# Moves the Strassen operand forms from the Vector engine to GpSimd and the spatial-gating normalisation to the Scalar engine, with a sign adjustment in the product sums

A Trainium2 kernel in raw Bass, reviewed for correctness before it was run.

## The reference

~~~python
import jax, jax.numpy as jnp
from jax import lax
import numpy as np
D_MODEL = 1024
BATCH = 1
SEQ = 1024
DEPTH = 2
CHUNK = 64
BRANCH_WIDTH = D_MODEL // 2
N_BRANCHES = 4
HEAD_DIM = 64
N_Q_HEADS = BRANCH_WIDTH // HEAD_DIM
N_KV_HEADS = 2
Q_PER_KV = N_Q_HEADS // N_KV_HEADS
KV_WIDTH = N_KV_HEADS * HEAD_DIM
WINDOW = 128
WINDOW_CHUNKS = WINDOW // CHUNK
ROPE_THETA = 10000.0
POOL_WINDOWS = (2, 4, 8, 16)
N_POOL_GROUPS = len(POOL_WINDOWS)
POOL_GROUP = BRANCH_WIDTH // N_POOL_GROUPS
SGU_CHUNK = 128
N_SGU_GROUPS = 4
SGU_GROUP = BRANCH_WIDTH // N_SGU_GROUPS
CONV_WIDTH = 31
EPS = 1e-6
_SIZES = (
    BRANCH_WIDTH, KV_WIDTH, KV_WIDTH, BRANCH_WIDTH,
    BRANCH_WIDTH, BRANCH_WIDTH,
    BRANCH_WIDTH, BRANCH_WIDTH, BRANCH_WIDTH,
    BRANCH_WIDTH, BRANCH_WIDTH, BRANCH_WIDTH,
    N_BRANCHES * D_MODEL,
)
IN_WIDTH = int(sum(_SIZES))
SPLIT_POINTS = tuple(int(v) for v in np.cumsum(_SIZES)[:-1])
kernel_name = "hybrid_parallel_gated_streaming_block"
def rms_norm(x, g):
    xf = x.astype(jnp.float32)
    y = xf * lax.rsqrt(jnp.mean(xf * xf, axis=-1, keepdims=True) + EPS)
    return (y * g.astype(jnp.float32)).astype(x.dtype)
def layer_norm(x, g, b):
    xf = x.astype(jnp.float32)
    mu = jnp.mean(xf, axis=-1, keepdims=True)
    xc = xf - mu
    y = xc * lax.rsqrt(jnp.mean(xc * xc, axis=-1, keepdims=True) + EPS)
    return (y * g.astype(jnp.float32) + b.astype(jnp.float32)).astype(x.dtype)
def rope_tables(seq):
    pos = jnp.arange(seq, dtype=jnp.float32)
    inv = 1.0 / (ROPE_THETA ** (jnp.arange(0, HEAD_DIM, 2, dtype=jnp.float32) / HEAD_DIM))
    ang = pos[:, None] * inv[None, :]
    return jnp.cos(ang), jnp.sin(ang)
def apply_rope(x, cos, sin):
    xf = x.astype(jnp.float32)
    x1, x2 = jnp.split(xf, 2, axis=-1)
    c = cos[None, :, None, :]
    s = sin[None, :, None, :]
    return jnp.concatenate([x1 * c - x2 * s, x2 * c + x1 * s], axis=-1).astype(x.dtype)
def window_attention(q, k, v, sinks):
    B, S = q.shape[0], q.shape[1]
    nc = S // CHUNK
    qb = q.reshape(B, nc, CHUNK, N_KV_HEADS, Q_PER_KV, HEAD_DIM)
    pad = ((0, 0), ((WINDOW_CHUNKS - 1) * CHUNK, 0), (0, 0), (0, 0))
    kp = jnp.pad(k, pad).reshape(B, nc + WINDOW_CHUNKS - 1, CHUNK, N_KV_HEADS, HEAD_DIM)
    vp = jnp.pad(v, pad).reshape(B, nc + WINDOW_CHUNKS - 1, CHUNK, N_KV_HEADS, HEAD_DIM)
    kb = jnp.concatenate([kp[:, i:i + nc] for i in range(WINDOW_CHUNKS)], axis=2)
    vb = jnp.concatenate([vp[:, i:i + nc] for i in range(WINDOW_CHUNKS)], axis=2)
    scale = HEAD_DIM ** -0.5
    s = jnp.einsum('bcqhgd,bckhd->bchgqk', qb, kb,
                   preferred_element_type=jnp.float32) * scale
    key_chunk = (jnp.arange(nc)[:, None] - (WINDOW_CHUNKS - 1)
                 + (jnp.arange(WINDOW) // CHUNK)[None, :])
    valid = key_chunk >= 0
    s = jnp.where(valid[None, :, None, None, None, :], s, -jnp.inf)
    sink = sinks.astype(jnp.float32).reshape(N_KV_HEADS, Q_PER_KV)[None, None, :, :, None, None]
    m = jnp.maximum(jnp.max(s, axis=-1, keepdims=True), sink)
    p = jnp.exp(s - m)
    p = p / (jnp.sum(p, axis=-1, keepdims=True) + jnp.exp(sink - m))
    o = jnp.einsum('bchgqk,bckhd->bcqhgd', p.astype(vb.dtype), vb)
    return o.reshape(B, S, N_Q_HEADS * HEAD_DIM)
def multiscale_pool(p, w_mix, scale):
    B, S, C = p.shape
    pf = p.astype(jnp.float32)
    cs = jnp.cumsum(pf, axis=1)
    t = jnp.arange(1, S + 1, dtype=jnp.float32)
    outs = []
    for gi, w in enumerate(POOL_WINDOWS):
        lo, hi = gi * POOL_GROUP, (gi + 1) * POOL_GROUP
        c = cs[..., lo:hi]
        lag = jnp.pad(c, ((0, 0), (w, 0), (0, 0)))[:, :S]
        mean = (c - lag) / jnp.minimum(t, float(w))[None, :, None]
        outs.append(mean - pf[..., lo:hi])
    pooled = jnp.stack(outs, axis=2).astype(p.dtype)
    mixed = jnp.einsum('bsgc,gcd->bsgd', pooled, w_mix).reshape(B, S, C)
    return mixed * scale
def spatial_gating(u, v, ln_g, ln_b, w_s, b_s):
    B, S, C = u.shape
    v = layer_norm(v, ln_g, ln_b)
    n = S // SGU_CHUNK
    vb = v.reshape(B, n, SGU_CHUNK, N_SGU_GROUPS, SGU_GROUP)
    blk = jnp.arange(SGU_CHUNK) // CHUNK
    mask = blk[None, :] <= blk[:, None]
    w = jnp.where(mask[None], w_s, jnp.zeros_like(w_s))
    mixed = jnp.einsum('gij,bnjgc->bnigc', w, vb) + b_s.T[None, None, :, :, None]
    return u * mixed.reshape(B, S, C)
def conformer_conv(a, b, conv_w, conv_b, ln_g, ln_b):
    h = a * jax.nn.sigmoid(b)
    C = h.shape[-1]
    h = lax.conv_general_dilated(h, conv_w[:, None, :].astype(h.dtype), window_strides=(1,),
                                 padding=[(CONV_WIDTH - 1, 0)],
                                 dimension_numbers=('NWC', 'WIO', 'NWC'),
                                 feature_group_count=C) + conv_b
    h = layer_norm(h, ln_g, ln_b)
    return jax.nn.silu(h)
def hybrid_layer(x, cos, sin, norm_g, w_in, q_norm_g, k_norm_g, attn_sinks, pool_mix, pool_scale,
                 sgu_ln_g, sgu_ln_b, sgu_w, sgu_b, conv_w, conv_b, conv_ln_g, conv_ln_b,
                 w_branch, w_out):
    B, S, D = x.shape
    h = rms_norm(x, norm_g)
    proj = h @ w_in
    (q, k, v, z_a, p_in, z_b, u, v_sgu, z_c, glu_a, glu_b, z_d,
     merge) = jnp.split(proj, SPLIT_POINTS, axis=-1)
    q = apply_rope(rms_norm(q.reshape(B, S, N_Q_HEADS, HEAD_DIM), q_norm_g), cos, sin)
    k = apply_rope(rms_norm(k.reshape(B, S, N_KV_HEADS, HEAD_DIM), k_norm_g), cos, sin)
    v = v.reshape(B, S, N_KV_HEADS, HEAD_DIM)
    o_a = window_attention(q, k, v, attn_sinks)
    o_b = multiscale_pool(p_in, pool_mix, pool_scale)
    o_c = spatial_gating(u, v_sgu, sgu_ln_g, sgu_ln_b, sgu_w, sgu_b)
    o_d = conformer_conv(glu_a, glu_b, conv_w, conv_b, conv_ln_g, conv_ln_b)
    branches = jnp.stack([o_a * jax.nn.silu(z_a), o_b * jax.nn.silu(z_b),
                          o_c * jax.nn.silu(z_c), o_d * jax.nn.silu(z_d)], axis=2)
    branch_out = jnp.einsum('bsnw,nwd->bsnd', branches, w_branch)
    gates = jax.nn.sigmoid(merge.reshape(B, S, N_BRANCHES, D))
    mixed = jnp.sum(gates * branch_out, axis=2)
    return x + mixed @ w_out
def setup_inputs(seed: int = 0) -> dict:
    key = jax.random.key(seed)
    ks = jax.random.split(key, 20)
    f32 = jnp.float32
    nrm = lambda k, shape, s: jax.random.normal(k, shape, f32) * s
    L, W = DEPTH, BRANCH_WIDTH
    return {
        "x": nrm(ks[0], (BATCH, SEQ, D_MODEL), 1.0),
        "norm_g": 1.0 + nrm(ks[1], (L, D_MODEL), 0.05),
        "w_in": nrm(ks[2], (L, D_MODEL, IN_WIDTH), D_MODEL ** -0.5),
        "q_norm_g": 1.0 + nrm(ks[3], (L, HEAD_DIM), 0.05),
        "k_norm_g": 1.0 + nrm(ks[4], (L, HEAD_DIM), 0.05),
        "attn_sinks": nrm(ks[5], (L, N_Q_HEADS), 0.5),
        "pool_mix": nrm(ks[6], (L, N_POOL_GROUPS, POOL_GROUP, POOL_GROUP), POOL_GROUP ** -0.5),
        "pool_scale": 1.0 + nrm(ks[7], (L, W), 0.1),
        "sgu_ln_g": 1.0 + nrm(ks[8], (L, W), 0.05),
        "sgu_ln_b": nrm(ks[9], (L, W), 0.02),
        "sgu_w": nrm(ks[10], (L, N_SGU_GROUPS, SGU_CHUNK, SGU_CHUNK), SGU_CHUNK ** -0.5),
        "sgu_b": 1.0 + nrm(ks[11], (L, N_SGU_GROUPS, SGU_CHUNK), 0.1),
        "conv_w": nrm(ks[12], (L, CONV_WIDTH, W), CONV_WIDTH ** -0.5),
        "conv_b": nrm(ks[13], (L, W), 0.02),
        "conv_ln_g": 1.0 + nrm(ks[14], (L, W), 0.05),
        "conv_ln_b": nrm(ks[15], (L, W), 0.02),
        "w_branch": nrm(ks[16], (L, N_BRANCHES, W, D_MODEL), W ** -0.5),
        "w_out": nrm(ks[17], (L, D_MODEL, D_MODEL), D_MODEL ** -0.5),
    }
def reference(x, norm_g, w_in, q_norm_g, k_norm_g, attn_sinks, pool_mix, pool_scale,
              sgu_ln_g, sgu_ln_b, sgu_w, sgu_b, conv_w, conv_b, conv_ln_g, conv_ln_b,
              w_branch, w_out):
    cos, sin = rope_tables(x.shape[1])
    h = x
    for l in range(DEPTH):
        h = hybrid_layer(h, cos, sin, norm_g[l], w_in[l], q_norm_g[l], k_norm_g[l], attn_sinks[l],
                         pool_mix[l], pool_scale[l], sgu_ln_g[l], sgu_ln_b[l], sgu_w[l], sgu_b[l],
                         conv_w[l], conv_b[l], conv_ln_g[l], conv_ln_b[l], w_branch[l], w_out[l])
    return h
_drawn_inputs = setup_inputs
def setup_inputs(seed=0):
    import zlib
    import numpy as np
    out = dict(_drawn_inputs(seed))
    spreads = {}
    factors = {'q_norm_g': 8.0,
     'k_norm_g': 8.0,
     'attn_sinks': 8.0,
     'sgu_ln_g': 3.358,
     'sgu_ln_b': 7.84,
     'conv_b': 5.627,
     'conv_ln_g': 3.896,
     'conv_ln_b': 8.0}
    for name, (base, spread) in spreads.items():
        noise = np.random.default_rng([zlib.crc32(name.encode()), seed]).standard_normal(out[name].shape)
        drawn = base * np.exp(spread * noise) if base else spread * noise
        out[name] = __import__('jax').numpy.asarray(drawn.astype(out[name].dtype))
    for name, factor in factors.items():
        out[name] = (out[name] * factor).astype(out[name].dtype)
    return out
~~~

## The kernel before

This version passed the check below.

Parts that the change does not touch are left out, as marked.

~~~python
from contextlib import ExitStack
import concourse.bass as bass
from concourse import mybir
from concourse.alu_op_type import AluOpType as ALU
F32 = mybir.dt.float32
F32R = mybir.dt.float32r
ACT = mybir.ActivationFunctionType
AX = mybir.AxisListType
P = 128
LAYERS = 2
D = 1024
SEQ = 1024
W = 512
HD = 64
CHUNK = 64
NCHUNK = SEQ // CHUNK
KT = D // P
WT = W // P
TT = SEQ // P
HALF = 512
TAPS = 31
PADC = TAPS + 1
SW = PADC + SEQ
POOL_W = (2, 4, 8, 16)
POOL_ORDER = (2, 3, 0, 1)
POOL_PAD = 16
PW = POOL_PAD + SEQ
EPS = 1e-6
SCALE = HD ** -0.5
NEG = -1e30
UK = 4
UW = UK * P
RAWS = 6
SLOTS = 4
WARMUP = 16
C_G = 0
C_CW = C_G + KT
C_CB = C_CW + WT * TAPS
C_CLG = C_CB + WT
C_CLB = C_CLG + WT
C_PS = C_CLB + WT
C_SG = C_PS + WT
C_SB = C_SG + WT
C_SINK = C_SB + WT
C_N = C_SINK + 8
R_BS, R_QK, R_N = 0, W, W + 2 * HD
MAXS, NMAX, SDIFF, PSUM_, ESINK, DEN, RDEN = range(7)
PLAIN = (("VS0", 8), ("VS1", 8), ("Q1", 8), ("KV1", 4), ("Q0", 8), ("KV0", 4))
STAGES = (("U", 2), ("ZC", 2), ("MC", 4), ("GLU", 4), ("ZA", 2), ("MA", 4), ("P", 2), ("ZB", 2), ("MB", 4),
          ("ZD", 2), ("MD", 4))
MERGES = ("MC", "MA", "MB", "MD")
GATES = ("ZC", "ZA", "ZB", "ZD")
PROD = ("p1", "p6", "p5", "p7", "p2", "p3", "p4")
BLOCKS = ("B11", "B12", "B22", "B21")
BANK_OF = {"p1": "a", "p6": "b", "p5": "c", "p7": "d", "p2": "a", "p3": "c", "p4": "d",
           "B11": "b", "B12": "a", "B22": "c", "B21": "d"}
TAKEN_BEFORE = {"p1": 0, "p6": 0, "p5": 0, "p7": 0, "p2": 1, "p3": 1, "p4": 1,
                "B11": 1, "B12": 2, "B22": 2, "B21": 2}
TAKES = {"U": (2, 2, 2, 2), "GLU": (2, 1, 3, 3), "P": (2, 1, 2, 2)}
TAKES.update({st: (3, 2, 3, 3) for st in MERGES}, **{st: (2, 2, 3, 3) for st in GATES})
SQUASHED = {"U": 0, "P": 0, "GLU": 1}
# ... lines 62 to 109 left out
UNIT, FORM, STEP, LAST, FREED, BANK, BANK_N, SQ, SQ_N, SUM, SUM_N = schedule()
UNITS, FORMS, STEPS = len(UNIT), len(FORM), len(STEP)
CONV_GLU, CONV_ZA, CONV_MA, CONV_P, CONV_ZB = 10, 6, 16, 6, 2
def hybrid_block(nc, x, wstream, cols, rows, sgu_wt, pool_mix, rope, ident_in, edge_in, out):
    ctx = ExitStack()
    with ctx:
# ... lines 116 to 125 left out
        def sem(name):
            return ctx.enter_context(nc.semaphore(name))
# ... lines 128 to 131 left out
        H_SLOT = {(0, 0): S_B11, (1, 0): S_B21, (0, 1): S_B12, (1, 1): S_B22}
        MIX_SLOT = {(0, 0): S_F5, (1, 0): S_F6, (0, 1): S_B12, (1, 1): S_F7}
        OPERAND = {"p1": S_B11, "p6": S_F6, "p5": S_F5, "p2": S_B21, "p7": S_F7, "p3": S_B22, "p4": S_F4}
# ... lines 135 to 143 left out
        XQ = {(0, 0): x11, (0, 1): x12, (1, 0): x21, (1, 1): x22}
# ... lines 145 to 172 left out
        sq = place("sq", [P, 2, HALF], F32, at_z + 4096)
        vs = place("vs", [P, TT, W], F32, at_t)
        krot = [place("krot0", [P, 4, P], F32, at_p), place("krot1", [P, 4, P], F32, at_t + 16384)]
        vt = place("vt", [P, TT, P], F32, at_s)
# ... lines 177 to 186 left out
        pt = [pt0, pt1, pt2, pt3]
        pool1 = place("pool1", [P, PW], F32, at_p + 4160)
        pool2 = place("pool2", [P, PW], F32, at_p + 8320)
        edge = place("edge", [P, WT, POOL_PAD], F32, at_p + 12480)
        ptmp = place("ptmp", [P, POOL_PAD], F32, at_p + 12736)
        csq = place("csq", [P, SEQ], F32, at_s)
        mx = [place(f"mx{d}", [P, SEQ], F32, at_z + 4096 * d) for d in range(5)]
        mx.append(place("mx5", [P, SEQ], F32, at_s))
        st = place("st", [P, 8, 8], F32)
        stq = place("stq", [P, 2, 32], F32)
        stv = place("stv", [P, TT, 6], F32)
        mv = place("mv", [P, TT, 2], F32)
        rstd = place("rstd", [P, 2, TT], F32)
        allp = place("allp", [P, LAYERS, C_N], F32)
        rms = place("rms", [P, TT // 2], F32)
        nsink = place("nsink", [P, 8], F32)
        epst = place("epst", [P, 1], F32)
        ones = place("ones", [P, P], F32)
        ident = place("ident", [P, P], F32)
        acc = ctx.enter_context(nc.psum_tensor("acc", [P, 2, SEQ], F32))
        aux = ctx.enter_context(nc.psum_tensor("aux", [P, 2, SEQ], F32))
        BANK_AP = dict(a=acc[:, 0, 0:HALF], b=acc[:, 0, HALF:SEQ], c=acc[:, 1, 0:HALF], d=acc[:, 1, HALF:SEQ])
        qd = nc.dram_tensor("qd", (TT, P, W), F32).ap()
        od = nc.dram_tensor("od", (TT, P, W), F32).ap()
        md = nc.dram_tensor("md", (KT, 2, P, HALF), F32).ap()
# ... lines 212 to 240 left out
        rms_spread = sem("rms_spread")
        h_scaled = sem("h_scaled")
        h_hi = sem("h_hi")
        h_ready = sem("h_ready")
        form_made = sem("form_made")
        form_hi = sem("form_hi")
        form_ready = sem("form_ready")
        row_summed = sem("row_summed")
        bias_made = sem("bias_made")
        vs_taken = sem("vs_taken")
        sgu_var = sem("sgu_var")
        sgu_root = sem("sgu_root")
        vs_ready = sem("vs_ready")
        sgu_mixed = sem("sgu_mixed")
        sgu_taken = sem("sgu_taken")
        squared = sem("squared")
        meansq = sem("meansq")
        meansq_root = sem("meansq_root")
        q_taken = sem("q_taken")
        kv_taken = sem("kv_taken")
        v_copied = sem("v_copied")
        roped = sem("roped")
        turned = sem("turned")
        turn_taken = sem("turn_taken")
        u_gated = sem("u_gated")
# ... lines 266 to 279 left out
        ob_ready = sem("ob_ready")
        conv_summed = sem("conv_summed")
        d_mean = sem("d_mean")
        d_centred = sem("d_centred")
        d_squared = sem("d_squared")
        d_sumsq = sem("d_sumsq")
        d_var = sem("d_var")
        d_root = sem("d_root")
        d_normed = sem("d_normed")
        d_act = sem("d_act")
        mix_hi = sem("mix_hi")
        mix_ready = sem("mix_ready")
        H_AT = {2: (0, 1), 3: (2, 3), 4: (4,), 5: (5,), 6: (6,), 7: (7,)}
        block = ctx.enter_context(nc.Block())
        def stepped(L, *key):
            return L * STEPS + STEP[key] + 1
        def split(L, *key):
            return L * FORMS + FORM[key] + 1
        def bank_n(L, bank, key, k=0):
            return L * BANK_N[bank] + BANK[key][bank] + k
        def squash_n(L, st, i, k):
            return L * SQ_N + SQ[st, i] + k
        def sum_n(L, st, i, k):
            return L * SUM_N + SUM[st, i] + k
        def gates_before(L, st):
            return (L * 4 + GATES.index(st)) * 8
        def first_gated(L, st):
            return (L * 4 + GATES.index(st)) * 2 + 2
        def adds_before(L, st):
            return L * 8 + {"MC": 0, "MA": 0, "MB": 4, "MD": 8}[st]
# ... lines 310 to 313 left out
        def merged_block(d, t):
            if d < 6:
                return mx[d][:, t * HALF:(t + 1) * HALF]
            return prev[:, BLOCKS.index((("B11", "B12"), ("B21", "B22"))[d - 6][t]), :]
        PLACE = {"B11": (0, 0), "B12": (0, 1), "B22": (1, 1), "B21": (1, 0)}
        def token_sum_at(stage):
            first = HALF if stage == 1 else 0
            return aux[:, 0, first:first + TT // 2]
        MIX_N = {key: n + 1 for n, key in enumerate(
            [(0, d) for d in range(6)] + [(1, 4), (1, 5)] + [(1, d) for d in range(4)]
            + [(0, 6), (0, 7), (1, 6), (1, 7)])}
        MIX_REST = ([(0, d) for d in range(6)] + [(1, 4), (1, 5), (0, 6), (0, 7)] + [(1, d) for d in range(4)]
# ... lines 326 to 332 left out
        def _(sp):
# ... lines 334 to 368 left out
            for L in range(LAYERS):
# ... lines 370 to 427 left out
                for t in range(2):
                    for d in range(KT):
# ... lines 430 to 441 left out
                        for h in range(2):
                            load_unit(L, "O", t, d, h)
        @block.gpsimd
        def _(pool):
            def loaded(L, *key):
                u = L * UNITS + UNIT[key]
                pool.wait_ge(raw_loaded[u % RAWS], 16 * (u // RAWS + 1))
                return raw[:, u % RAWS, :]
            def unit(L, *key):
                return raw[:, (L * UNITS + UNIT[key]) % RAWS, :]
            def low(L, src, *key):
                f = L * FORMS + FORM[key]
                pool.wait_ge(hi_made, f + 1)
                nc.gpsimd.tensor_tensor(wlo[:, f % SLOTS, :], src, whi[:, f % SLOTS, :].bitcast(F32),
                                        ALU.subtract).then_inc(lo_made, 1)
            def add(out, a, b, done):
                nc.gpsimd.tensor_tensor(out, a, b, ALU.add).then_inc(done, 1)
            def add_block(L, st, i, q):
                n = BLOCKS.index(q)
                bank = BANK_OF[q]
                pool.wait_ge(taken[bank], bank_n(L, bank, (st, i), {"B11": 2, "B12": 3, "B22": 3, "B21": 3}[q]))
                if (st, i) == ("MA", 0):
                    pool.wait_ge(m_stored[n], 16 * 4 * (L + 1))
                elif i == 0:
                    pool.wait_ge(m_added[n], 16 * adds_before(L, st))
                r, t = PLACE[q]
                pool.dma_start(md[2 * i + r, t], prev[:, n, :], accum_op=ALU.add).then_inc(m_added[n], 16)
            for L in range(LAYERS):
                for name, n in PLAIN:
                    for k in range(n):
                        if (L, name, k) == (0, "VS0", SLOTS):
                            for e in range(1, KT):
                                pool.wait_ge(xsq_ready, KT + e + 1)
                                if e > 1:
                                    pool.wait_ge(xsq_pooled, e - 1)
                                add(sumsq[:, HALF:SEQ], sumsq[:, HALF:SEQ], sqs[:, e, :], xsq_pooled)
                        low(L, loaded(L, name, k), name, k)
                before = None
                for st, n in STAGES:
                    for i in range(n):
                        w21, w22 = loaded(L, st, i, "w21"), loaded(L, st, i, "w22")
                        first, second = wsum[:, 0, :], wsum[:, 1, :]
                        pool.wait_ge(lo_made, split(L, st, i, "p1") - 1)
                        add(first, w21, w22, sums_made)
                        w11 = loaded(L, st, i, "w11")
                        pool.wait_ge(sums_made, sum_n(L, st, i, 1))
                        add(second, first, w11, sums_made)
                        low(L, w11, st, i, "p1")
                        low(L, second, st, i, "p6")
                        if before:
                            add_block(L, *before, "B11")
                        add(w21, w21, w11, sums_made)
                        low(L, first, st, i, "p5")
                        if before:
# ... lines 496 to 498 left out
                        w12 = loaded(L, st, i, "w12")
                        pool.wait_ge(lo_made, split(L, st, i, "p5"))
                        add(first, second, w12, sums_made)
                        if before:
                            add_block(L, *before, "B21")
# ... lines 504 to 515 left out
        def _(pe):
            def three(dst, hi, lo, slot, kt0, first, last, cols=slice(0, HALF), resumed=False):
                for k in range(UK):
                    wh = whi[:, slot, k * P:(k + 1) * P]
# ... lines 520 to 546 left out
            def token_major(L, name, n, t, banks, between=None):
                for k in range(n):
                    f = L * FORMS + FORM[name, k]
                    pe.wait_ge(lo_made, f + 1)
                    if name == "VS0":
                        pe.wait_ge(h_ready, L * 2 * KT + k + 1)
                    if name == "VS1" and k == 0:
                        pe.wait_ge(h_ready, L * 2 * KT + 2 * KT)
                    per = KT // n
                    width = W // per
                    for tile in range(4):
# ... lines 558 to 560 left out
                        for e in range(per):
                            kk = k * per + e
                            s = H_SLOT[kk // UK, t]
                            at = slice(tile * P, (tile + 1) * P)
                            w_at = slice(e * width, (e + 1) * width)
                            for m, (h, w) in enumerate(((fhi, whi), (flo, whi), (fhi, wlo))):
                                mm = nc.tensor.matmul(dst, h[s][:, kk % UK, at], w[:, f % SLOTS, w_at],
# ... lines 568 to 579 left out
                                          ones[:, 0:1], start=True, stop=True)
                mm.then_inc(tok_summed, 1)
            def spread(stage, t):
                pe.wait_ge(rms_diag, stage + 1)
                nc.tensor.matmul(aux[:, 1, t * HALF:(t + 1) * HALF], ones[:],
                                 diag[:].rearrange("p n c -> p (n c)"),
                                 start=True, stop=True).then_inc(rms_spread, 1)
            def row_sums(L):
                pe.wait_ge(bias_made, 2 * L + 1)
                nc.tensor.matmul(aux[:, 0, HALF:SEQ], ones[:], sgt[:].rearrange("p g i -> p (g i)"),
                                 start=True, stop=True).then_inc(row_summed, 1)
            def sgu_mix(L, groups):
                pe.wait_ge(vs_ready, L + 1)
                pe.wait_ge(kv_taken, 4 * L + 2)
                for g in groups:
                    if g >= 2:
                        pe.wait_ge(sgu_taken, 4 * L + g - 1)
                    for n in range(TT):
                        mm = nc.tensor.matmul(aux[:, g % 2, n * P:(n + 1) * P], vs[:, n, g * P:(g + 1) * P],
                                              sgt[:, g, :], start=True, stop=True)
                    mm.then_inc(sgu_mixed, 1)
            def turn_q(L, n):
                tiles = ((4, 5), (6, 7), (0, 1), (2, 3))[n]
                pe.wait_ge(kv_taken, 4 * L + 4)
                pe.wait_ge(roped, 6 * L + (1, 2, 4, 5)[n])
                if n >= 2:
                    pe.wait_ge(turn_taken, 9 * L + 2 * (n - 1))
                for e, t in enumerate(tiles):
                    for j in range(WT):
                        mm = nc.tensor.transpose(aux[:, n % 2, e * HALF + j * P:e * HALF + (j + 1) * P],
# ... lines 610 to 751 left out
        def _(act):
# ... lines 753 to 777 left out
            FORM_KEY = {n: key for key, n in FORM.items()}
# ... lines 779 to 789 left out
            def rms_stage(stage):
                act.wait_ge(tok_summed, stage + 1)
                nc.scalar.activation(rms[:], token_sum_at(stage), ACT.Sqrt, bias=epst[:],
                                     scale=1.0 / D).then_inc(rms_root, 1)
            def h_rounded(stage, k):
                act.wait_ge(h_scaled, stage * KT + k + 1)
                copy(fhi[H_SLOT[k // UK, stage % 2]][:, k % UK, :], x_block(k, stage % 2)).then_inc(h_hi, 1)
            def form_rounded(L, n):
                src, slot = ((x11, S_F5), (x12, S_F7), (x22, S_F6), (x21, S_F4))[n // 2]
                act.wait_ge(form_made, 8 * L + n + 1)
                at = slice(n % 2 * 2, n % 2 * 2 + 2)
                copy(fhi[slot][:, at, :], src[:, at, :]).then_inc(form_hi, 1)
# ... lines 802 to 822 left out
            def branch_rounded(L, st, i, q, src):
# ... lines 824 to 826 left out
                else:
                    act.wait_ge(gate_mul, (L * 4 + GATES.index(st)) * 6 + 3 * i + ("C22", "C12", "C21").index(q) + 1)
                at = slice(t * HALF, (t + 1) * HALF)
                j = tile_of(st, i, r)
# ... lines 831 to 861 left out
                squash(L, st, i, "C21", ACT.Sigmoid)
                next_high(L, st, i, "p4")
                if "p4" in after:
                    after["p4"]()
                next_high(L, st, i, "bA")
                if "bA" in after:
                    after["bA"]()
                next_high(L, st, i, "bB")
            def branch_c(j):
                return oc[:, j, :]
            def branch_d(j):
                return conv[:, j, PADC:SW]
            def square_q(L, n):
                tile = (4, 6, 0, 2)[n]
                nc.scalar.activation(rotq[:, tile:tile + 2, :].rearrange("p t c -> p (t c)"), acc[:, n % 2, :],
                                     ACT.Square).then_inc(squared, 1)
            def square_k(L, t):
                banks = aux[:].rearrange("p a (b c) -> p (a b) c", c=HALF)
                nc.scalar.activation(krot[t][:], banks[:, :, 0:P], ACT.Square).then_inc(squared, 1)
                copy(vt[:, 4 * t:4 * t + 4, :], banks[:, :, P:2 * P]).then_inc(kv_taken, 1)
            def root(L, n, width):
                act.wait_ge(meansq, 6 * L + n + 1)
                nc.scalar.activation(stq[:, 1, n % 2 * 16:n % 2 * 16 + width], stq[:, 0, n % 2 * 16:n % 2 * 16 + width],
                                     ACT.Sqrt, bias=epst[:], scale=1.0 / HD).then_inc(meansq_root, 1)
            def take_turned_q(L, n):
                first = (4, 6, 0, 2)[n]
# ... lines 888 to 922 left out
            def take_mixed(L, n):
                j = POOL_ORDER[n]
                act.wait_ge(pool_mixed, L * WT + n + 1)
                nc.scalar.activation(oc[:, j, :], aux[:, 0, :], ACT.Copy,
                                     scale=allp[:, L, C_PS + j:C_PS + j + 1]).then_inc(ob_ready, 1)
            def mix_rounded(L, t, d):
                q = {(0, 0): "B11", (0, 1): "B12", (1, 1): "B22", (1, 0): "B21"}[d % 2, t]
# ... lines 930 to 950 left out
            for L in range(LAYERS):
# ... lines 952 to 969 left out
                for p in range(2):
                    copy(vs[:, 2 * p:2 * p + 2, :].rearrange("p t c -> p (t c)"), acc[:, p, :]).then_inc(vs_taken, 1)
                for k in range(8):
                    next_high(L, "VS1", k)
                    if k >= 1 and k < 7:
                        form_rounded(L, k - 1)
                for p in range(2):
                    copy(vs[:, 4 + 2 * p:6 + 2 * p, :].rearrange("p t c -> p (t c)"), aux[:, p, :]
                         ).then_inc(vs_taken, 1)
                for k in range(8):
                    next_high(L, "Q1", k)
                    if k == 4:
                        act.wait_ge(sgu_var, L + 1)
                        nc.scalar.activation(rstd[:, 0, :], mv[:, :, 1], ACT.Sqrt, bias=epst[:]).then_inc(sgu_root, 1)
                square_q(L, 0)
                square_q(L, 1)
                next_high(L, "KV1", 0)
                root(L, 0, 16)
                root(L, 1, 16)
                for k in range(1, 4):
                    next_high(L, "KV1", k)
                square_k(L, 1)
                form_rounded(L, 6)
                form_rounded(L, 7)
                next_high(L, "Q0", 0)
                root(L, 2, 8)
                for k in range(1, 8):
                    next_high(L, "Q0", k)
                square_q(L, 2)
                square_q(L, 3)
                next_high(L, "KV0", 0)
                root(L, 3, 16)
                root(L, 4, 16)
                for k in range(1, 4):
# ... lines 1004 to 1054 left out
                def normal_root():
                    act.wait_ge(d_var, L + 1)
                    nc.scalar.activation(conv[:, WT, PADC:SW], aux[:, 0, :], ACT.Sqrt, bias=epst[:],
                                         scale=1.0 / W).then_inc(d_root, 1)
                def swish(js):
                    for j in js:
                        act.wait_ge(d_normed, L * WT + j + 1)
                        nc.scalar.activation(conv[:, j, PADC:SW], conv[:, j, PADC:SW], ACT.Silu,
                                             bias=allp[:, L, C_CLB + j:C_CLB + j + 1],
                                             scale=allp[:, L, C_CLG + j:C_CLG + j + 1]).then_inc(d_act, 1)
                merge_pair(L, "MB", 0)
                merge_pair(L, "MB", 1)
# ... lines 1067 to 1102 left out
        def _(dve):
            def mul(out, a, b):
                return nc.vector.tensor_tensor(out, a, b, ALU.mult)
            def add(out, a, b):
                return nc.vector.tensor_tensor(out, a, b, ALU.add)
            def sub(out, a, b):
                return nc.vector.tensor_tensor(out, a, b, ALU.subtract)
            def scaled(out, a, s, b, op):
                return nc.vector.scalar_tensor_tensor(out=out, in0=a, scalar=s, in1=b, op0=ALU.mult, op1=op)
            def square_added(n):
# ... lines 1113 to 1117 left out
                dve.drain()
                add(half, half, sq[:, k % 2, :]).then_inc(xsq_added, 1)
            def rms_diagonals(stage):
                dve.wait_ge(rms_root, stage + 1)
                nc.vector.reciprocal(rms[:], rms[:])
                dve.drain()
                mul(diag[:], ident[:].unsqueeze(1).to_broadcast([P, TT // 2, P]),
                    rms[:].unsqueeze(2).to_broadcast([P, TT // 2, P])).then_inc(rms_diag, 1)
            def h_scale(stage, k):
                t = stage % 2
                if k == 0:
                    dve.wait_ge(rms_spread, stage + 1)
                scaled(x_block(k, t), x_block(k, t), allp[:, stage // 2, C_G + k:C_G + k + 1],
                       aux[:, 1, t * HALF:(t + 1) * HALF], ALU.mult).then_inc(h_scaled, 1)
            def h_rest(stage, k):
                t = stage % 2
                dve.wait_ge(h_hi, stage * KT + k + 1)
                s = H_SLOT[k // UK, t]
                sub(flo[s][:, k % UK, :], x_block(k, t), fhi[s][:, k % UK, :].bitcast(F32)).then_inc(h_ready, 1)
            def h_all(stage, at, between):
                for k in range(KT + 2):
                    if k == at:
                        between()
                    if k < KT:
                        h_scale(stage, k)
                    if k >= 2:
                        h_rest(stage, k - 2)
            def form(L, n):
                at = slice(n % 2 * 2, n % 2 * 2 + 2)
                b11, b12, b22, b21 = (q[:, at, :] for q in (x11, x12, x22, x21))
                if n < 2:
                    op = sub(b11, b11, b12)
                elif n < 4:
                    op = sub(b12, b22, b12)
                elif n < 6:
                    op = scaled(b22, b22, -1.0, b11, ALU.subtract)
                else:
                    op = scaled(b21, b22, -1.0, b21, ALU.subtract)
                op.then_inc(form_made, 1)
            def form_rest(L, n):
                src, slot = ((x11, S_F5), (x12, S_F7), (x22, S_F6), (x21, S_F4))[n // 2]
                at = slice(n % 2 * 2, n % 2 * 2 + 2)
                dve.wait_ge(form_hi, 8 * L + n + 1)
                sub(flo[slot][:, at, :], src[:, at, :], fhi[slot][:, at, :].bitcast(F32)).then_inc(form_ready, 1)
            CHUNKS = ((4, 2, WT), (6, 2, WT), (4, 4, 1), (0, 2, WT), (2, 2, WT), (0, 4, 1))
            def rope_view(n):
                t0, nt, nh = CHUNKS[n]
                if nh == 1:
                    return krot[t0 // 4][:], aux[:].rearrange("p a (b c) -> p (a b) c", c=HALF)[:, :, 0:P]
                return rotq[:, t0:t0 + nt, :], acc[:, t0 // 2 % 2, :].rearrange("p (t c) -> p t c", t=2)
            def mean_squares(L, n):
                t0, nt, nh = CHUNKS[n]
                rot, _ = rope_view(n)
                dve.wait_ge(squared, 6 * L + n + 1)
                nc.vector.tensor_reduce(stq[:, 0, n % 2 * 16:n % 2 * 16 + nt * nh * 2],
                                        rot.rearrange("p t (h d) -> p (t h) d", d=HD),
                                        AX.X, ALU.add).then_inc(meansq, 1)
            def normalise(L, n):
                t0, nt, nh = CHUNKS[n]
                rot, psum = rope_view(n)
                w = nt * nh * 2
                at = slice(n % 2 * 16, n % 2 * 16 + w)
                dve.wait_ge(meansq_root, 6 * L + n + 1)
                nc.vector.reciprocal(stq[:, 1, at], stq[:, 1, at])
                dve.drain()
                r = stq[:, 1, at].rearrange("p (t h) -> p t h", t=nt).unsqueeze(3).to_broadcast([P, nt, nh * 2, HD])
                mul(rot.rearrange("p t (h d) -> p t h d", d=HD), psum.rearrange("p t (h d) -> p t h d", d=HD), r
                    ).then_inc(kv_taken if nh == 1 else q_taken, 1)
            def rotate_steps(L, n):
# ... lines 1187 to 1201 left out
                def third():
                    dve.drain()
                    sub(lo, f[0], f[1])
                    add(hi, f[2], f[3]).then_inc(roped, 1)
                return first, second, third
            def rotate(L, n):
                for step in rotate_steps(L, n):
                    step()
            def mix_taken(L, g):
                dve.wait_ge(sgu_mixed, 4 * L + g + 1)
                bias = rowb[:, R_BS + g * P:R_BS + (g + 1) * P].unsqueeze(1).to_broadcast([P, TT, P])
                scaled(oc[:, g, :].rearrange("p (n i) -> p n i", i=P), aux[:, g % 2, :].rearrange("p (n i) -> p n i", i=P),
                       allp[:, L, C_SG + g:C_SG + g + 1], bias, ALU.add).then_inc(sgu_taken, 1)
            def sum_x(L, st, i):
                x_ = xs[:, i % 2, :]
                dve.wait_ge(taken["a"], bank_n(L, "a", (st, i), 1))
                dve.wait_ge(step_done, stepped(L, st, i, "p6"))
                add(x_, x_, BANK_AP["b"]).then_inc(taken["b"], 1)
            def sum_v(L, st, i):
                dve.wait_ge(step_done, stepped(L, st, i, "p5"))
                dve.drain()
                add(v1[:], xs[:, i % 2, :], BANK_AP["c"]).then_inc(taken["c"], 1)
            def sum_22(L, st, i, dst):
                dve.wait_ge(step_done, stepped(L, st, i, "p7"))
                dve.drain()
                scaled(dst, v1[:], -1.0, BANK_AP["d"], ALU.subtract).then_inc(taken["d"], 1)
            def sum_12(L, st, i, dst):
                dve.wait_ge(step_done, stepped(L, st, i, "p3"))
                dve.drain()
                return add(dst, v1[:], BANK_AP["c"])
            def sum_21(L, st, i, dst):
                dve.wait_ge(step_done, stepped(L, st, i, "p4"))
                dve.drain()
                return scaled(dst, xs[:, i % 2, :], -1.0, BANK_AP["d"], ALU.subtract)
            convf = conv[:].rearrange("p s t -> p (s t)")
            def taps(L, n0, n1):
                for n in range(n0, min(n1, WT * TAPS)):
# ... lines 1239 to 1243 left out
                    if k == 0:
                        nc.vector.tensor_scalar(aux[:, 1, :], h, w, allp[:, L, C_CB + j:C_CB + j + 1], ALU.mult, ALU.add)
                    else:
                        o = convf[:, j * SW + PADC:(j + 1) * SW] if k == TAPS - 1 else aux[:, 1, :]
                        scaled(o, h, w, aux[:, 1, :], ALU.add)
            def gate(L, st, i, q, src):
                r, t = {"C11": (0, 0), "C22": (1, 1), "C12": (0, 1), "C21": (1, 0)}[q]
                dve.wait_ge(squashed, squash_n(L, st, i, ("C22", "C11", "C12", "C21").index(q) + 1))
                s = src(tile_of(st, i, r))[:, t * HALF:(t + 1) * HALF]
                if q == "C11":
# ... lines 1254 to 1257 left out
            def gate_rest(L, st, i, q, src):
# ... lines 1259 to 1264 left out
                if q == "C11":
                    sub(blo[:, j, at], src(j)[:, at], bhi[:, j, at].bitcast(F32)).then_inc(gated, 1)
                else:
                    bank = {"C22": "b", "C12": "c", "C21": "d"}[q]
                    sub(blo[:, j, at], BANK_AP[bank], bhi[:, j, at].bitcast(F32)).then_inc(taken[bank], 1)
            def gate_pair(L, st, i, src, tap0=0, tap_n=0, between=None):
                n = [tap0 + tap_n * e // 6 for e in range(7)]
# ... lines 1272 to 1301 left out
            def merge_block(L, st, i, q):
# ... lines 1303 to 1321 left out
                else:
# ... lines 1323 to 1329 left out
                    dve.drain()
                    add(merged_block(d, t), merged_block(d, t), BANK_AP[bank]).then_inc(taken[bank], 1)
            def merge_sums(L, st, i, between):
                sum_x(L, st, i)
# ... lines 1334 to 1346 left out
            def row_max(L, m):
# ... lines 1348 to 1357 left out
                dve.drain()
                sub(st[:, SDIFF, :], st[:, NMAX, :], nsink[:]).then_inc(rowmax, 1)
            def prob_norm(L, m):
                dve.wait_ge(probs_ready, L * TT + m + 1)
# ... lines 1362 to 1366 left out
            def take_probs(L, m):
                dve.wait_ge(p_turned, L * TT + m + 1)
                nc.vector.tensor_copy(probt[:].rearrange("p n q -> p (n q)"), aux[:, 1, :]).then_inc(pt_ready, 1)
            def take_o(L, m):
                dve.wait_ge(pv_done, L * TT + m + 1)
# ... lines 1372 to 1376 left out
            def pool_steps(L, j):
# ... lines 1378 to 1383 left out
                def finished():
# ... lines 1385 to 1391 left out
                    dve.drain()
                    nc.vector.tensor_copy(pt[j][:, POOL_PAD:2 * POOL_PAD], ptmp[:]).then_inc(pooled_ready, 1)
                return [lambda e=e: doubled(e) for e in range(len(levels) - 1)] + [finished]
            def branch_c(j):
                return oc[:, j, :]
            def branch_d(j):
                return conv[:, j, PADC:SW]
            nc.vector.memset(ones[:], 1.0)
            nc.vector.memset(epst[:], EPS)
            nc.vector.memset(st[:], 0.0).then_inc(consts_made, 1)
            for k in range(KT):
                square_added(k)
# ... lines 1404 to 1407 left out
            for L in range(LAYERS):
                if L:
                    rms_diagonals(2 * L + 1)
                nc.vector.tensor_scalar(nsink[:], allp[:, L, C_SINK:C_SINK + 8], -1.0, None, ALU.mult)
                dve.wait_ge(rows_loaded, 32 * (L + 1))
                nc.vector.memset(sgt[CHUNK:P, :, 0:CHUNK], 0.0).then_inc(bias_made, 1)
                def row_bias():
                    dve.wait_ge(row_summed, L + 1)
                    for g in range(WT):
                        bias = rowb[:, R_BS + g * P:R_BS + (g + 1) * P]
                        op = scaled(bias, aux[:, 0, HALF + g * P:HALF + (g + 1) * P],
                                    allp[:, L, C_SB + g:C_SB + g + 1], bias, ALU.add)
                    op.then_inc(bias_made, 1)
                h_all(2 * L + 1, KT - 1, row_bias)
                for n in range(8):
                    dve.drain()
                    form(L, n)
                    if n >= 2:
                        form_rest(L, n - 2)
                dve.wait_ge(rope_loaded, 32 * (L + 1))
                for q in range(2):
                    for n, (tab, half) in enumerate(((cosb, 0), (sinb, 1), (cosb, 1), (sinb, 0))):
                        g0 = R_QK + q * HD + half * (HD // 2)
                        g = rowb[:, g0:g0 + HD // 2].unsqueeze(1).to_broadcast([P, TT, HD // 2])
                        mul(ropeb[:, q, n, :, :], tab[:], g)
                for t in range(TT):
                    if t % 2 == 0:
                        dve.wait_ge(vs_taken, 4 * L + t // 2 + 1)
                    nc.vector.bn_stats(stv[:, t, :], vs[:, t, :])
                dve.drain()
                for t in range(TT):
                    op = nc.vector.bn_aggr(mv[:, t, :], stv[:, t, :])
                op.then_inc(sgu_var, 1)
                dve.wait_ge(sgu_root, L + 1)
                nc.vector.reciprocal(rstd[:, 1, :], rstd[:, 0, :])
                dve.drain()
                for t in range(TT):
                    op = nc.vector.tensor_scalar(vs[:, t, :], vs[:, t, :], mv[:, t, 0:1], rstd[:, 1, t:t + 1],
                                                 ALU.subtract, ALU.mult)
                op.then_inc(vs_ready, 1)
                mean_squares(L, 0)
                mean_squares(L, 1)
                normalise(L, 0)
                normalise(L, 1)
                rotate(L, 0)
                mean_squares(L, 2)
                normalise(L, 2)
                form_rest(L, 6)
                form_rest(L, 7)
                mix_taken(L, 0)
                mix_taken(L, 1)
                rotate(L, 1)
# ... lines 1460 to 1590 left out
                def centre(j):
                    scaled(cv[j], aux[:, 0, :], -1.0 / W, cv[j], ALU.add).then_inc(d_centred, 1)
                def conv_sum(a, b, done=None):
                    dve.drain()
# ... lines 1595 to 1597 left out
                def add_square(j):
                    dve.wait_ge(d_squared, L * WT + j + 1)
                    dve.drain()
                    add(cv[WT], cv[WT], csq[:]).then_inc(d_sumsq, 1)
                merge_sums(L, "MB", 1, (lambda: conv_sum(cv[0], cv[1]), lambda: conv_sum(cv[WT], cv[2]),
                                        lambda: conv_sum(cv[WT], cv[3], conv_summed)) + (nothing,) * 5)
# ... lines 1604 to 1640 left out
                for t in range(2):
                    for d in range(KT):
                        bank = "abcd"[d % 4]
                        dve.wait_ge(xin_loaded[(t * KT + d) // 2], 32 * (L + 1))
                        dve.wait_ge(step_done, stepped(L, "O", t, d, 1))
                        add(x_block(d, t), x_block(d, t), BANK_AP[bank]).then_inc(taken[bank], 1)
                        if L + 1 == LAYERS:
                            continue
# ... lines 1649 to 1665 left out
def kernel(**inputs):
# ... lines 1667 to 1715 left out
    assert wstream.shape[0] == LAYERS * UNITS
    def tiles(v):
        return np.moveaxis(v.reshape(*v.shape[:-1], -1, P), -1, 0)
    cols = []
# ... lines 1720 to 1746 left out
    args = [nc.dram_tensor(k, v.shape, mybir.dt.from_np(v.dtype), kind="ExternalInput").ap()
            for k, v in arrays.items()]
    res = nc.dram_tensor("out", (D, SEQ), F32, kind="ExternalOutput").ap()
# ... lines 1750 to 1753 left out
~~~

## The change

The change relieves the Vector engine in the plain-projection phase. GpSimd now builds the eight in-place operand forms of the fast matrix multiplication, interleaved with its weight splitting. The Scalar engine normalises the spatial-gating values as `rstd * v - mean * rstd`, from a small per-token shift that the Vector engine prepares. GpSimd uses plain two-input adds and subtracts, so the p6 operand changes sign and `sum_x` subtracts that product instead of adding it.

~~~diff
--- before.py
+++ after.py
@@ -195,8 +195,9 @@
         st = place("st", [P, 8, 8], F32)
         stq = place("stq", [P, 2, 32], F32)
         stv = place("stv", [P, TT, 6], F32)
         mv = place("mv", [P, TT, 2], F32)
+        shift = place("shift", [P, TT], F32)
         rstd = place("rstd", [P, 2, TT], F32)
         allp = place("allp", [P, LAYERS, C_N], F32)
         rms = place("rms", [P, TT // 2], F32)
         nsink = place("nsink", [P, 8], F32)
@@ -249,8 +250,9 @@
         bias_made = sem("bias_made")
         vs_taken = sem("vs_taken")
         sgu_var = sem("sgu_var")
         sgu_root = sem("sgu_root")
+        vs_scales = sem("vs_scales")
         vs_ready = sem("vs_ready")
         sgu_mixed = sem("sgu_mixed")
         sgu_taken = sem("sgu_taken")
         squared = sem("squared")
@@ -288,8 +290,9 @@
         d_normed = sem("d_normed")
         d_act = sem("d_act")
         mix_hi = sem("mix_hi")
         mix_ready = sem("mix_ready")
+        FORM_AT = [("VS1", 4), ("VS1", 5), ("VS1", 6), ("VS1", 7), ("Q1", 0), ("Q1", 1), ("Q1", 2), ("Q1", 3)]
         H_AT = {2: (0, 1), 3: (2, 3), 4: (4,), 5: (5,), 6: (6,), 7: (7,)}
         block = ctx.enter_context(nc.Block())
         def stepped(L, *key):
             return L * STEPS + STEP[key] + 1
@@ -455,8 +458,24 @@
                 nc.gpsimd.tensor_tensor(wlo[:, f % SLOTS, :], src, whi[:, f % SLOTS, :].bitcast(F32),
                                         ALU.subtract).then_inc(lo_made, 1)
             def add(out, a, b, done):
                 nc.gpsimd.tensor_tensor(out, a, b, ALU.add).then_inc(done, 1)
+            def form(L, n):
+                at = slice(n % 2 * 2, n % 2 * 2 + 2)
+                b11, b12, b22, b21 = (q[:, at, :] for q in (x11, x12, x22, x21))
+                if n == 0:
+                    pool.wait_ge(h_ready, (L + 1) * 2 * KT)
+                if n >= 4:
+                    pool.wait_ge(form_made, 8 * L + n - 1)
+                if n < 2:
+                    op = nc.gpsimd.tensor_tensor(b11, b11, b12, ALU.subtract)
+                elif n < 4:
+                    op = nc.gpsimd.tensor_tensor(b12, b22, b12, ALU.subtract)
+                elif n < 6:
+                    op = nc.gpsimd.tensor_tensor(b22, b22, b11, ALU.add)
+                else:
+                    op = nc.gpsimd.tensor_tensor(b21, b22, b21, ALU.subtract)
+                op.then_inc(form_made, 1)
             def add_block(L, st, i, q):
                 n = BLOCKS.index(q)
                 bank = BANK_OF[q]
                 pool.wait_ge(taken[bank], bank_n(L, bank, (st, i), {"B11": 2, "B12": 3, "B22": 3, "B21": 3}[q]))
@@ -475,8 +494,10 @@
                                 if e > 1:
                                     pool.wait_ge(xsq_pooled, e - 1)
                                 add(sumsq[:, HALF:SEQ], sumsq[:, HALF:SEQ], sqs[:, e, :], xsq_pooled)
                         low(L, loaded(L, name, k), name, k)
+                        if (name, k) in FORM_AT:
+                            form(L, FORM_AT.index((name, k)))
                 before = None
                 for st, n in STAGES:
                     for i in range(n):
                         w21, w22 = loaded(L, st, i, "w21"), loaded(L, st, i, "w22")
@@ -588,9 +609,9 @@
                 pe.wait_ge(bias_made, 2 * L + 1)
                 nc.tensor.matmul(aux[:, 0, HALF:SEQ], ones[:], sgt[:].rearrange("p g i -> p (g i)"),
                                  start=True, stop=True).then_inc(row_summed, 1)
             def sgu_mix(L, groups):
-                pe.wait_ge(vs_ready, L + 1)
+                pe.wait_ge(vs_ready, TT * (L + 1))
                 pe.wait_ge(kv_taken, 4 * L + 2)
                 for g in groups:
                     if g >= 2:
                         pe.wait_ge(sgu_taken, 4 * L + g - 1)
@@ -870,8 +891,13 @@
             def branch_c(j):
                 return oc[:, j, :]
             def branch_d(j):
                 return conv[:, j, PADC:SW]
+            def normal_vs(L, tiles):
+                act.wait_ge(vs_scales, L + 1)
+                for t in tiles:
+                    nc.scalar.activation(vs[:, t, :], vs[:, t, :], ACT.Identity, bias=shift[:, t:t + 1],
+                                         scale=rstd[:, 1, t:t + 1]).then_inc(vs_ready, 1)
             def square_q(L, n):
                 tile = (4, 6, 0, 2)[n]
                 nc.scalar.activation(rotq[:, tile:tile + 2, :].rearrange("p t c -> p (t c)"), acc[:, n % 2, :],
                                      ACT.Square).then_inc(squared, 1)
@@ -980,15 +1006,19 @@
                     next_high(L, "Q1", k)
                     if k == 4:
                         act.wait_ge(sgu_var, L + 1)
                         nc.scalar.activation(rstd[:, 0, :], mv[:, :, 1], ACT.Sqrt, bias=epst[:]).then_inc(sgu_root, 1)
+                    if k == 6:
+                        normal_vs(L, range(4))
                 square_q(L, 0)
                 square_q(L, 1)
                 next_high(L, "KV1", 0)
                 root(L, 0, 16)
                 root(L, 1, 16)
                 for k in range(1, 4):
                     next_high(L, "KV1", k)
+                    if k == 2:
+                        normal_vs(L, range(4, TT))
                 square_k(L, 1)
                 form_rounded(L, 6)
                 form_rounded(L, 7)
                 next_high(L, "Q0", 0)
@@ -1141,20 +1171,8 @@
                     if k < KT:
                         h_scale(stage, k)
                     if k >= 2:
                         h_rest(stage, k - 2)
-            def form(L, n):
-                at = slice(n % 2 * 2, n % 2 * 2 + 2)
-                b11, b12, b22, b21 = (q[:, at, :] for q in (x11, x12, x22, x21))
-                if n < 2:
-                    op = sub(b11, b11, b12)
-                elif n < 4:
-                    op = sub(b12, b22, b12)
-                elif n < 6:
-                    op = scaled(b22, b22, -1.0, b11, ALU.subtract)
-                else:
-                    op = scaled(b21, b22, -1.0, b21, ALU.subtract)
-                op.then_inc(form_made, 1)
             def form_rest(L, n):
                 src, slot = ((x11, S_F5), (x12, S_F7), (x22, S_F6), (x21, S_F4))[n // 2]
                 at = slice(n % 2 * 2, n % 2 * 2 + 2)
                 dve.wait_ge(form_hi, 8 * L + n + 1)
@@ -1215,9 +1233,9 @@
             def sum_x(L, st, i):
                 x_ = xs[:, i % 2, :]
                 dve.wait_ge(taken["a"], bank_n(L, "a", (st, i), 1))
                 dve.wait_ge(step_done, stepped(L, st, i, "p6"))
-                add(x_, x_, BANK_AP["b"]).then_inc(taken["b"], 1)
+                sub(x_, x_, BANK_AP["b"]).then_inc(taken["b"], 1)
             def sum_v(L, st, i):
                 dve.wait_ge(step_done, stepped(L, st, i, "p5"))
                 dve.drain()
                 add(v1[:], xs[:, i % 2, :], BANK_AP["c"]).then_inc(taken["c"], 1)
@@ -1418,34 +1436,31 @@
                         op = scaled(bias, aux[:, 0, HALF + g * P:HALF + (g + 1) * P],
                                     allp[:, L, C_SB + g:C_SB + g + 1], bias, ALU.add)
                     op.then_inc(bias_made, 1)
                 h_all(2 * L + 1, KT - 1, row_bias)
-                for n in range(8):
-                    dve.drain()
-                    form(L, n)
-                    if n >= 2:
-                        form_rest(L, n - 2)
                 dve.wait_ge(rope_loaded, 32 * (L + 1))
                 for q in range(2):
                     for n, (tab, half) in enumerate(((cosb, 0), (sinb, 1), (cosb, 1), (sinb, 0))):
                         g0 = R_QK + q * HD + half * (HD // 2)
                         g = rowb[:, g0:g0 + HD // 2].unsqueeze(1).to_broadcast([P, TT, HD // 2])
                         mul(ropeb[:, q, n, :, :], tab[:], g)
+                form_rest(L, 0)
+                form_rest(L, 1)
                 for t in range(TT):
                     if t % 2 == 0:
                         dve.wait_ge(vs_taken, 4 * L + t // 2 + 1)
+                    if t == TT // 2:
+                        for n in range(2, 6):
+                            form_rest(L, n)
                     nc.vector.bn_stats(stv[:, t, :], vs[:, t, :])
                 dve.drain()
                 for t in range(TT):
                     op = nc.vector.bn_aggr(mv[:, t, :], stv[:, t, :])
                 op.then_inc(sgu_var, 1)
                 dve.wait_ge(sgu_root, L + 1)
                 nc.vector.reciprocal(rstd[:, 1, :], rstd[:, 0, :])
                 dve.drain()
-                for t in range(TT):
-                    op = nc.vector.tensor_scalar(vs[:, t, :], vs[:, t, :], mv[:, t, 0:1], rstd[:, 1, t:t + 1],
-                                                 ALU.subtract, ALU.mult)
-                op.then_inc(vs_ready, 1)
+                scaled(shift[:], mv[:, :, 0], -1.0, rstd[:, 1, :], ALU.mult).then_inc(vs_scales, 1)
                 mean_squares(L, 0)
                 mean_squares(L, 1)
                 normalise(L, 0)
                 normalise(L, 1)
~~~

## The check

The check is the build for the chip, then a run in the instruction-level simulator with its race detector on. The run must end, and the outputs must be finite and agree with the reference within bounds. The ways it can end:

A. it passes
B. a data race: two accesses to the same memory (SBUF, PSUM or DRAM) that nothing orders, a PSUM bank conflict among them
C. a semaphore race: a wait that different increments can meet, or an increment or clear that is not ordered with a wait and can change what the wait sees
D. deadlock or hang: instructions wait on each other for ever, whether the build finds the cycle, the simulator stops, or the run times out
E. NaN or inf turns up in an output or on the way
F. wrong values: finite, but they differ from the reference by more than the check allows
G. a read of memory that was never written or still holds another tile's data, or an access out of bounds
H. the build refuses the kernel: no space, an operand or instruction that the hardware rules do not allow, or a check of the builder such as low-precision accumulation
I. the chip stops the program with an error

## The review, before the run

**Algebra of the forms.** The old x22 form was `-b22 - b11`; the new one is `b22 + b11`, exactly its negative. `form` 6 and 7 were `-b22 - b21` on the old sign. They are now `b22 - b21` on the new sign, so the p4 operand is unchanged. Only p6 flips, and `sub(x_, x_, BANK_AP["b"])` undoes it. sum_v, sum_22, sum_12 and sum_21 see the same x as before.

**x before the forms.** DVE scales x, ACT rounds it and DVE `h_rest` reads it. Pool waits `h_ready >= (L + 1) * 2 * KT`. There are KT increments per stage and two stages per layer, so the wait covers every `h_rest`. Through h_hi it also covers every ACT read.

**Form against form on Pool.**
- Form 4 needs form 0's b11 and must follow form 2's read of b22. The wait `8 * L + n - 1` gives 8L+3, so forms 0 to 2 are done.
- Forms 5, 6 and 7 wait for 4, 5 and 6 completions, which covers forms 3, 4 and 5 in turn.
- Form 2 overwrites b12, which form 0 reads, with no explicit wait. It follows `low("VS1", 6)`, whose high half should come from `next_high("VS1", 2)` with SLOTS = 4. ACT issues that after `form_rounded(0)`, which waited for form 0. Form 3 against form 1 works the same way.

**Deadlock among ACT, Pool and PE.** ACT runs `form_rounded(n)` after `next_high("VS1", n+1)`. Pool makes form n after `low` of position VS1 4+n. With a look-ahead of four, `next_high("VS1", n)` already made that high half. Forms 4 and 5, at Q1 0 and 1, follow the same arithmetic. Forms 6 and 7 are rounded only after KV1. PE's VS1 work does not need form_ready.

**DVE order.** `form_rest` 0 and 1 need VS1 k = 1 and 2 on ACT. `form_rest` 2 to 5 come after the vs_taken 4L+3 wait, and ACT signals that after `form_rounded(5)`. The form_ready order stays 0 to 7.

**Readers of the finished forms.** form_made leads to form_hi and then form_ready, so anything that waits on form_ready is also ordered after Pool.

**SGU chain.**
- ACT's root at Q1 k = 4 waits sgu_var. DVE then takes the reciprocal, drains, writes shift and increments vs_scales. ACT's `normal_vs` waits at k = 6. No edge runs back.
- vs was read by bn_stats before vs_scales, so the in-place ACT write is ordered.
- vs_ready gets 4 + 4 = 8 increments per layer against `TT * (L + 1)`.
- PE also waits kv_taken 4L+2, which ACT and DVE reach after both normal_vs calls, so the later normalisation adds no cycle.
- - In layer 1, `rstd[:, 1, :]` and shift are rewritten only after sgu_root, which ACT signals after layer 0's normal_vs.

**Legality.** Bias and scale as [P,1] operands are already used in `swish`, and the Trainium skill's page "ScalarE: Activation LUTs" allows pointer operands for both. Pool touches only SBUF. shift is 32 bytes per partition and one semaphore is added.

**Numerics.** `v * rstd + shift` adds one rounding of mean*rstd. The mean should be small against the deviation, so this is harmless.

**Least trust.** The `ropeb` products now run before any `form_rest`, where they used to follow `form_rest(5)`. ropeb is 8192 bytes in a heavily overlaid SBUF, and its address is not shown. An overlap with a live x block would be a race. The rope_loaded wait also comes earlier. It blocks only if the unseen load waits on forms, because ACT, PE and Pool can now advance to Q1 4 without DVE. The unseen body of `next_high` and the remaining SBUF space are the other unknowns. No shown line points to a failure in any of these.

Chances: A 77%, B 8%, C 2%, D 4%, E 1%, F 4%, G 1%, H 3%, I 0%.

Forecast: A.

## The result

The version passed the check.

## An earlier try

An earlier version of this change failed with a data race:

~~~text
RaceCondition: Single-core race (core 0)
WRITE(fhi3_52) without proper synchronization with prior op READ(fhi3_52) which is PE instruction #222, but this WRITE is only synchronized with PE instructions through #219.
Prior Instruction I-4017 :  PE Matmult out=[dt.float32@acc_set:[[2048, 128], [1, 512]]] in=[dt.float32r@wlo_78_set:[[2048, 128], [1, 512]], dt.float32r@fhi3_52_set:[[2048, 128], [1, 128]]] start_tensor_calc=False stop_tensor_calc=False tile_size=(128, 128) tile_position=(0, 0) 
Current Instruction I-14849 : ACT Activation wait:S[form_made]>=7 out=[dt.float32r@fhi3_52_set:[[2048, 128], [1, 1024]]] in=[dt.float32@x21_69_set:[[2048, 128], [1, 1024]], 0, 1, 0] func=ActivationFunctionType.Copy  update:S[form_hi]++1
~~~

From that version to this one:

~~~diff
--- before.py
+++ after.py
@@ -991,41 +991,42 @@
                             h_rounded(2 * L + 1, e)
                     next_high(L, "VS0", k)
                     if not L:
                         for e in ks_:
                             h_rounded(2 * L + 1, e)
                 for p in range(2):
                     copy(vs[:, 2 * p:2 * p + 2, :].rearrange("p t c -> p (t c)"), acc[:, p, :]).then_inc(vs_taken, 1)
                 for k in range(8):
                     next_high(L, "VS1", k)
-                    if k >= 1:
+                    if k >= 1 and k < 7:
                         form_rounded(L, k - 1)
                 for p in range(2):
                     copy(vs[:, 4 + 2 * p:6 + 2 * p, :].rearrange("p t c -> p (t c)"), aux[:, p, :]
                          ).then_inc(vs_taken, 1)
-                form_rounded(L, 7)
                 for k in range(8):
                     next_high(L, "Q1", k)
                     if k == 4:
                         act.wait_ge(sgu_var, L + 1)
                         nc.scalar.activation(rstd[:, 0, :], mv[:, :, 1], ACT.Sqrt, bias=epst[:]).then_inc(sgu_root, 1)
                     if k == 6:
                         normal_vs(L, range(4))
                 square_q(L, 0)
                 square_q(L, 1)
                 next_high(L, "KV1", 0)
                 root(L, 0, 16)
                 root(L, 1, 16)
                 for k in range(1, 4):
                     next_high(L, "KV1", k)
                     if k == 2:
                         normal_vs(L, range(4, TT))
                 square_k(L, 1)
+                form_rounded(L, 6)
+                form_rounded(L, 7)
                 next_high(L, "Q0", 0)
                 root(L, 2, 8)
                 for k in range(1, 8):
                     next_high(L, "Q0", k)
                 square_q(L, 2)
                 square_q(L, 3)
                 next_high(L, "KV0", 0)
                 root(L, 3, 16)
                 root(L, 4, 16)
@@ -1453,27 +1454,27 @@
                     nc.vector.bn_stats(stv[:, t, :], vs[:, t, :])
                 dve.drain()
                 for t in range(TT):
                     op = nc.vector.bn_aggr(mv[:, t, :], stv[:, t, :])
                 op.then_inc(sgu_var, 1)
                 dve.wait_ge(sgu_root, L + 1)
                 nc.vector.reciprocal(rstd[:, 1, :], rstd[:, 0, :])
                 dve.drain()
                 scaled(shift[:], mv[:, :, 0], -1.0, rstd[:, 1, :], ALU.mult).then_inc(vs_scales, 1)
-                form_rest(L, 6)
-                form_rest(L, 7)
                 mean_squares(L, 0)
                 mean_squares(L, 1)
                 normalise(L, 0)
                 normalise(L, 1)
                 rotate(L, 0)
                 mean_squares(L, 2)
                 normalise(L, 2)
+                form_rest(L, 6)
+                form_rest(L, 7)
                 mix_taken(L, 0)
                 mix_taken(L, 1)
                 rotate(L, 1)
                 rotate(L, 2)
                 mix_taken(L, 2)
                 mix_taken(L, 3)
                 mean_squares(L, 3)
                 mean_squares(L, 4)
                 normalise(L, 3)
~~~

## Which parts matter

Each of these was run through the same check:

- the change without its part at lines 292 to 479 (from `H_AT = {2: (0, 1), 3: (2, 3), 4: (4,), 5: (5,), 6: (6,), 7: (7,)}`) of the kernel before: deadlocked ("DeadlockException: Deadlock detected! / simulate(): machine quiescent with 48 timeline(s) still parked — deadlock: /   core 0 I-1408: parked on SemWait { wait: SyncWait { sync_type: semaphore, id: 155, ant_name: Some("hi_made"), wait_mode: sem_ge_imm, wait_value: Some(15), wait_reg: None }, receive_overhead_ns: 35 }")

## Why

Two runs decide the riskiest places. The rest is read from the lines.

**Pool forms against ACT's weight rounding.** In Pool's order, form 0 follows `low` for `("VS1", 4)`, and `low` for VS1 6 comes later. In ACT's order, `form_rounded(L, 0)` at VS1 k = 1 comes before `next_high(L, "VS1", 2)`.

The run without lines 292 to 479 left nobody making forms, and a wait on `hi_made` for 15 stayed parked. `pool.wait_ge(hi_made, f + 1)` asks 15 at f = 14. With FORM numbered in PLAIN order, that is eight VS0 units and then VS1 6. The numbers fit ACT stopped at `form_rounded(0, 0)` on `form_made >= 1`, with 14 high halves made, and Pool stopped at `low` of VS1 6. So `next_high(VS1, k)` makes the half four units ahead.

With the part in place, Pool reaches form 0 two units before that point. A FORM_AT two units later would place form 0 behind the `low` that ACT must feed, a cycle (not run).

**Form against form on Pool.** The same chain orders form 2's write of b12 after form 0's read. ACT passes form_made 1, then makes the half that `low(VS1, 6)` waits for, and form 2 follows that `low`. Forms 4 to 7 have `pool.wait_ge(form_made, 8 * L + n - 1)`.

**Rounded forms into shared slots.** OPERAND uses S_B11, S_B21 and S_B22 but never S_B12. This suggests that S_F4 reuses S_B12's buffer. The slot numbers are left out.

The earlier try put `form_rounded(L, 6)` right after `next_high(L, "VS1", 7)`. The flagged write waits `form_made` >= 7, which is L = 0, n = 6, and it reads x21. PE read the same buffer later than ACT knew. If #219 is the last VS1 product, #220 to #222 are Q1 unit 0, tile 0, in the order (fhi, whi), (flo, whi), (fhi, wlo). The third reads wlo and writes acc with start and stop false, as the message says. That #219 is VS1's last is not shown.

The final version, like the kernel before, rounds forms 6 and 7 after `square_k(L, 1)`, past `next_high(L, "KV1", 3)`. With four slots that call should wait for PE's use of KV1 3, the last plain read of second-half tokens. DVE's low half moves with it, because `form_rest` waits `form_hi`.

**h before forms.** `pool.wait_ge(h_ready, (L + 1) * 2 * KT)` asks 16 per layer: two stages of eight `h_rest`. A count one stage short would not by itself cover DVE's second-stage reads of x. A longer chain may still order them: PE waits for all of `h_ready` before VS1 0, `next_high(L, "VS1", 0)` should wait for PE's use of that unit's slot, and form 0 follows `low` of VS1 4, which that call feeds (not run).

**Signs.** New x22 is `b22 + b11`, the negative of the old form. The p4 form `b22 - b21` compensates, and `sub(x_, x_, BANK_AP["b"])` compensates p6. Keeping the old add in `sum_x` would give finite wrong values (not run).

**SGU scaling.** `shift` is -mean * rstd. `vs_scales` follows it, ACT normalises 4 + 4 tiles, and `pe.wait_ge(vs_ready, TT * (L + 1))` asks 8 per layer. The old wait `L + 1` would pass after the first tile in layer 0, though `pe.wait_ge(kv_taken, 4 * L + 2)` needs the increment of `square_k(L, 1)`, which ACT issues after both `normal_vs` calls (not run).

**Not settled.** The bodies of `next_high` and `token_major`'s per-tile waits, the SBUF overlay and the address of `ropeb` are left out. The moved `ropeb` products were not tested alone. The pass covers them only as a whole.

## On a chip

The Trainium skill's page on SBUF says a Vector instruction with two SBUF inputs and a GpSimd instruction that reads SBUF contend for a shared port, and the later one blocks fully. The forms on Pool and the subtractions of `form_rest` on DVE are of these kinds, so how much time the move saves on a chip is open, and no timing is shown. No chip run is shown for the values either.

## The review in hindsight

The forecast was right. The deciding step was the unit count: "whose high half should come from `next_high("VS1", 2)` with SLOTS = 4". The parked wait at 15 in the run with the forms left out agrees with it. That count closed both the deadlock question and the order of form 2 after form 0.

There is one real gap. The review traced the x blocks but not the destinations of the rounded forms, `fhi[slot]` and `flo[slot]`, against the plain products still reading them. It noted "Forms 6 and 7 are rounded only after KV1" and used this only for the deadlock argument. It did not ask why those two alone wait. The earlier try, which rounded the two sooner, failed at that spot; the reviewed change leaves them where the kernel before had them. The shown lines pointed there: OPERAND lacks S_B12, and `form_rounded(L, 6)` stands apart from the loop that rounds the other six.

Its place of least trust, `ropeb`, drew no complaint from the check. The address of `ropeb` is left out, so the doubt was fair but stays unconfirmed.

## What to carry to other kernels

When a producer moves to another engine and later steps are moved with it, check the destination buffers of those steps, not only the producer's own operands. An earlier try here raced because it rounded a form sooner, into a buffer that PE could still be reading. Where one engine both feeds and waits on another, count the look-ahead in units and place the new work before the unit whose feed depends on it. When an operand changes sign, follow every sum that takes its product.
